# A change to a kernel

A Trainium2 kernel in raw Bass. Each change is traced through the code before it is run; then its result is given, and at the end why.

## The inputs

From the reference program:

~~~python
D_MODEL = 1024
BATCH = 1
SEQ = 256
DEPTH = 2
MEM_LEN = 256
EPS = 1e-6
CONV_A_WIDTH = D_MODEL // 2
CONV_A_KERNEL = 31
DIL_PATTERNS = ((128, 1), (512, 4), (2048, 16))
DIL_GROUPS = len(DIL_PATTERNS)
DIL_HEADS = 4
DIL_HEAD_DIM = 64
DIL_WIDTH = DIL_GROUPS * DIL_HEADS * DIL_HEAD_DIM
DIL_OUT = DIL_HEADS * DIL_HEAD_DIM
BLOCK = 128
SC_WIDTH = D_MODEL // 2
SC_KERNEL = 3
N_BRANCH = 3
OFF_A = 0
OFF_Q = OFF_A + 2 * CONV_A_WIDTH
OFF_K = OFF_Q + DIL_WIDTH
OFF_V = OFF_K + DIL_WIDTH
OFF_CB = OFF_V + DIL_WIDTH
OFF_CC = OFF_CB + SC_WIDTH
OFF_CH = OFF_CC + SC_WIDTH
OFF_G = OFF_CH + SC_WIDTH
N_IN = OFF_G + N_BRANCH * D_MODEL
XATTN_HEADS = 4
XATTN_HEAD_DIM = D_MODEL // XATTN_HEADS
D_FF = ((8 * D_MODEL // 3 + 255) // 256) * 256
N_EXPERTS = 8
TOP_K = 2
MOE_FF = 7 * D_MODEL // 2
N_DENSE = (DEPTH + 1) // 2
N_MOE = DEPTH // 2
kernel_name = "hybrid_conv_dilated_shortconv_moe_block"
_drawn_inputs = setup_inputs
def setup_inputs(seed: int = 0) -> dict:
    key = jax.random.key(seed)
    ks = iter(jax.random.split(key, 40))
    def nrm(shape, scale):
        return jax.random.normal(next(ks), shape, jnp.float32) * scale
    def gain(shape):
        return 1.0 + nrm(shape, 0.02)
    L = DEPTH
    return {
        "x": nrm((BATCH, SEQ, D_MODEL), 1.0),
        "mem": nrm((BATCH, MEM_LEN, D_MODEL), 1.0),
        "norm_mix_g": gain((L, D_MODEL)),
        "w_in": nrm((L, D_MODEL, N_IN), D_MODEL ** -0.5),
        "b_in": nrm((L, N_IN), 0.02),
        "a_conv_w": nrm((L, CONV_A_KERNEL, CONV_A_WIDTH), CONV_A_KERNEL ** -0.5),
        "a_conv_b": nrm((L, CONV_A_WIDTH), 0.02),
        "a_ln_g": gain((L, CONV_A_WIDTH)),
        "a_ln_b": nrm((L, CONV_A_WIDTH), 0.02),
        "a_w_out": nrm((L, CONV_A_WIDTH, D_MODEL), CONV_A_WIDTH ** -0.5),
        "b_w_out": nrm((L, DIL_OUT, D_MODEL), DIL_OUT ** -0.5),
        "c_conv_w": nrm((L, SC_KERNEL, SC_WIDTH), SC_KERNEL ** -0.5),
        "c_w_out": nrm((L, SC_WIDTH, D_MODEL), SC_WIDTH ** -0.5),
        "w_o": nrm((L, D_MODEL, D_MODEL), D_MODEL ** -0.5),
        "norm_x_g": gain((L, D_MODEL)),
        "norm_mem_g": gain((L, D_MODEL)),
        "xq_w": nrm((L, D_MODEL, D_MODEL), D_MODEL ** -0.5),
        "xk_w": nrm((L, D_MODEL, D_MODEL), D_MODEL ** -0.5),
        "xv_w": nrm((L, D_MODEL, D_MODEL), D_MODEL ** -0.5),
        "xo_w": nrm((L, D_MODEL, D_MODEL), D_MODEL ** -0.5),
        "norm_ffn_g": gain((L, D_MODEL)),
        "ffn_w1": nrm((N_DENSE, D_MODEL, D_FF), D_MODEL ** -0.5),
        "ffn_w3": nrm((N_DENSE, D_MODEL, D_FF), D_MODEL ** -0.5),
        "ffn_w2": nrm((N_DENSE, D_FF, D_MODEL), D_FF ** -0.5),
        "moe_router": nrm((N_MOE, D_MODEL, N_EXPERTS), D_MODEL ** -0.5),
        "moe_w1": nrm((N_MOE, N_EXPERTS, D_MODEL, MOE_FF), D_MODEL ** -0.5),
        "moe_w3": nrm((N_MOE, N_EXPERTS, D_MODEL, MOE_FF), D_MODEL ** -0.5),
        "moe_w2": nrm((N_MOE, N_EXPERTS, MOE_FF, D_MODEL), MOE_FF ** -0.5),
        "final_g": gain((D_MODEL,)),
    }
def setup_inputs(seed=0):
    import zlib
    import numpy as np
    out = dict(_drawn_inputs(seed))
    spreads = {}
    factors = {'a_ln_b': 2.807,
     'norm_x_g': 5.042,
     'norm_mem_g': 4.225,
     'final_g': 7.495,
     'norm_ffn_g': 3.41}
    for name, (base, spread) in spreads.items():
        noise = np.random.default_rng([zlib.crc32(name.encode()), seed]).standard_normal(out[name].shape)
        drawn = base * np.exp(spread * noise) if base else spread * noise
        out[name] = __import__('jax').numpy.asarray(drawn.astype(out[name].dtype))
    for name, factor in factors.items():
        out[name] = (out[name] * factor).astype(out[name].dtype)
    return out
~~~

## The kernel

This version passes the check below. Parts that the changes do not touch are left out, as marked.

~~~python
import concourse.bass as bass
from concourse import mybir
from contextlib import ExitStack
F32 = mybir.dt.float32
F32R = mybir.dt.float32r
BF16 = mybir.dt.bfloat16
U32 = mybir.dt.uint32
I32 = mybir.dt.int32
ALU = mybir.AluOpType
ACT = mybir.ActivationFunctionType
AX = mybir.AxisListType
P = 128
D = 1024
S = 256
DB = D // P
# ... lines 16 to 19 left out
AB = AW // P
# ... lines 21 to 28 left out
RAW, SPLIT = 6, 3
CW = 2048
NEG = -1e30
PLAN = [("agate", 0), ("aval", 0), ("agate", 1), ("aval", 1)]
# ... lines 33 to 38 left out
AT = {what: c for c, what in enumerate(PLAN)}
IN_BLOCK = {"aval": 0, "agate": 2, "q": 4, "k": 7, "v": 10, "cb": 13, "cc": 15, "ch": 17, "ga": 19, "gb": 23, "gc": 27}
C_FFN = len(PLAN)
HEAD_AT = [10, 13, 16, 19]
OT_AT = 23
CONV_C_AT = {17: (0, 1), 20: (2, 3)}
# ... lines 45 to 57 stand in the diff
UNSCALED = (0, 2, 3)
WIDE = ("q", "k", "cb", "cc", "ch", "gc", "gb", "ga", "wo", "xq", "xo")
GATES = [what for what in PLAN if what[0] in ("gc", "gb", "ga") and what != ("ga", 3)]
G_MIX, G_X, G_MEM, G_FFN, A_CB, A_LG, A_LB, C_CW = 0, 16, 32, 48, 64, 72, 80, 88
def trunk(nc, x_cols, mem_cols, columns, b_in, moe_router, final_g, stream, out):
    with ExitStack() as ctx:
        def sb(name, shape, dt=F32):
            return ctx.enter_context(nc.sbuf_tensor(name, shape, dt))
        def sem(name):
            return ctx.enter_context(nc.semaphore(name))
# ... lines 68 to 70 left out
        h_hl = sb("h_hl", [P, DB, 2, S], F32R)
        act_hl = sb("act_hl", [P, 4096], F32R)
        xT = sb("xT", [P, DB, S])
        memhat = sb("memhat", [P, DB, S])
        U = sb("U", [P, 14720])
        par = sb("par", [P, 4, P])
# ... lines 77 to 79 left out
        rstd = sb("rstd", [P, S])
        router = sb("router", [P, DB, NE])
        small = sb("small", [P, 36])
        psum = ctx.enter_context(nc.psum_tensor("psum", [P, 8, 512], F32))
        bank = [psum[:, i, :] for i in range(8)]
# ... lines 85 to 100 left out
        sq, hf = u(0, DB, S), u(2048, DB, S)
        qT, kT = u(0, 6, S), u(1536, 6, S)
        vtok = u(3072, TB, GROUPS * HEADS * DH)
        apad = u(4608, AB, KA - 1 + S)
        aacc, agate = u(5752, AB, S), u(5752, AB, S)
# ... lines 106 to 124 left out
        sil, gf = u(4096, 2, 512), u(5120, 2, 512)
# ... lines 126 to 168 left out
        lo_ready = sem("lo_ready")
        w_used = sem("w_used")
# ... lines 171 to 177 left out
        x_ready = sem("x_ready")
# ... lines 179 to 181 left out
        ss_done = sem("ss_done")
        rt_ready = sem("rt_ready")
# ... lines 184 to 192 stand in the diff
        gated = sem("gated")
        pads = sem("pads")
# ... lines 195 to 228 left out
        def local(n):
            lay = int(n >= BASE[1])
            return lay, n - BASE[lay]
        def kind(n):
            return PLAN[local(n)[1]][0]
# ... lines 234 to 240 left out
        def x_at(q, pair):
            return (x_ready, 4 * q - 4 + pair + 1) if q else (in_x[pair], 16)
        def used_words(n):
# ... lines 244 to 255 stand in the diff
        def summed(n):
            return wide(n) and kind(n) not in ("wo", "xo")
# ... lines 258 to 262 left out
        def gate_at(lay, what):
            return len(GATES) * lay + GATES.index(what) + 1
# ... lines 265 to 271 stand in the diff
                return x_ready, 12 * lay + (0 if kind(n) == "wo" else 4) + PLAN[c][1] + 1
            dense = [BASE[i] + k for i in range(LAYERS) for k in range(C_FFN) if PLAN[k][0] not in ("wo", "xo")]
            mine = by_vector(n)
            return (out_dve if mine else out_act), sum(1 for m in dense if m <= n and by_vector(m) == mine)
        def norm_bank(q):
            return bank[3 if q == 3 else 7]
        LN_BANK = (5, 6)
        @block.sync
        def _(sp):
            def load(at, src, wait=None, words=CW):
                if wait is not None:
                    sp.wait_ge(lo_ready, wait)
                sp.dma_start(raw[:, at, 0:words], src[:, 0:words]).then_inc(w_raw[at], 16)
            def dense(n):
                load(n % RAW, stream[n], n - RAW + 1 if n >= RAW else None, used_words(n))
            sp.dma_start(par[:, 3, :], columns[:, 3, :]).then_inc(in_gain, 16)
            for n in range(PARTED):
                for i in range(4):
                    words = slice(512 * i, 512 * i + 512)
                    sp.dma_start(raw[:, n, words], stream[n, :, words]).then_inc((in_part[n] + [w_raw[n]])[i], 16)
                if n == 1:
                    sp.dma_start(par[:, 0:3, :], columns[:, 0:3, :]).then_inc(in_par, 16)
            for lay in range(LAYERS):
                b = BASE[lay]
                for c, (what, i) in enumerate(PLAN):
                    n = b + c
                    if c == RAW:
                        if lay == 0:
                            sp.dma_start(memhat[:], mem_cols).then_inc(in_mem, 16)
                            sp.dma_start(router[:], moe_router[0].rearrange("(k p) e -> p k e", p=P)).then_inc(in_rt, 16)
                        else:
                            sp.wait_ge(hf_ready, 16)
                        sp.dma_start(vbias, b_in[lay:lay + 1, 2560:3328].to_broadcast([P, 768])).then_inc(in_vb, 16)
                    if n >= PARTED:
                        dense(n)
                if lay == 0:
                    f = b + C_FFN
                    dense(f)
                    dense(f + 1)
                    with sp.Fori(0, (FFB - 1) // 2) as i:
                        for c in range(6):
                            n0 = f + 2 + c
                            load(n0 % RAW, stream[bass.ds(6 * i + n0, 1)].rearrange("a p w -> p (a w)"), 6 * i + n0 - RAW + 1)
                    dense(f + 3 * FFB - 1)
            def experts(r):
                first = MOE + NE * PER_E * r
                def fetch(e, c):
                    if isinstance(e, int):
                        n = first + PER_E * e + c
                        dst, done, _ = landed(n)
                        if n < EXTRA:
                            sp.wait_ge(lo_ready, n - RAW + 1)
# ... lines 324 to 442 left out
        def _(act):
# ... lines 444 to 448 left out
            def split(n):
                split_at(*landed(n), n, n - SPLIT + 1 if n >= SPLIT else None, used_words(n))
# ... lines 451 to 462 left out
            def raw_hi(q, pair):
# ... lines 464 to 468 left out
                ins.then_inc(xg_hi_s, 1)
            def norm_hi(q, pairs=range(4)):
                for pair in pairs:
                    act.wait_ge(hf_ready, 4 * q + pair + 1)
                    act.activation(h_hl[:, 2 * pair:2 * pair + 2, 0, :], hf[:, 2 * pair:2 * pair + 2, :],
                                   ACT.Copy).then_inc(h_hi_s, 1)
            for i in range(4):
                act.dma_start(xT[:, 2 * i:2 * i + 2, :], x_cols[:, 2 * i:2 * i + 2, :]).then_inc(in_x[i], 16)
# ... lines 477 to 488 left out
            for i in range(4):
# ... lines 490 to 495 stand in the diff
                return par[:, 0, 62 * lay + cblock:62 * lay + cblock + 1]
# ... lines 497 to 509 left out
            def post(n):
                lay, c = local(n)
                b = BASE[lay]
                what, i = PLAN[c]
# ... lines 514 to 520 stand in the diff
                        act.wait_ge(pads, 2 * (lay + 1))
                    if what == "ga":
                        act.wait_ge(gated, 8 * lay + i + 1)
                    first, to = halves(n)[0], whole(lay, what, i)
                    if what == "xq":
                        act.activation(to, first, ACT.Copy).then_inc(half_s, 1)
                    else:
                        for k in range(2):
                            ins = act.activation(to[:, k, :], first[:, k, :], ACT.Identity, bias=bias(lay, 2 * blk + k))
                        ins.then_inc(half_s, 1)
                elif (what, i) == ("ga", 3):
                    act.wait_ge(gated, 8 * lay + i + 1)
                    src = bank[2 * (n % 2)]
                    for k in range(2):
                        ins = act.activation(gates[:, 2 * i + k, :], src[:, 256 * k:256 * k + 256], ACT.Sigmoid,
                                             bias=bias(lay, 2 * blk + k))
# ... lines 537 to 591 left out
                if c == AT["xo", 0] and lay:
# ... lines 593 to 613 stand in the diff
                    what, i = PLAN[c]
                    s_, val = taken(n)
                    act.wait_ge(s_, val)
                    act.activation(whole(lay, what, i), whole(lay, what, i), ACT.Sigmoid).then_inc(sig, 1)
# ... lines 618 to 622 left out
                if n == 6:
                    act.wait_ge(mss_done, 1)
                    s_, val = taken(3)
                    act.wait_ge(s_, val)
                    act.activation(rstd[:], bank[7][:, 0:256], ACT.Sqrt, bias=small[:, 32:33]).then_inc(mrt_ready, 1)
# ... lines 628 to 633 left out
                if c == LN_AT[1]:
                    act.wait_ge(ln_st, 2 * lay + 2)
                    act.activation(rstd[:], bank[LN_BANK[1]][:, 0:256], ACT.Sqrt, scale=float(D) / AW,
                                   bias=small[:, 32:33]).then_inc(ln_rt, 1)
                if c == LN_AT[1] + 1:
                    act.wait_ge(ln_y, lay + 1)
                    for k in range(AB):
                        ins = act.activation(asq[:, k, :], aacc[:, k, :], ACT.Silu,
                                             scale=par[:, 3, A_LG + 4 * lay + k:A_LG + 4 * lay + k + 1],
                                             bias=par[:, 3, A_LB + 4 * lay + k:A_LB + 4 * lay + k + 1])
# ... lines 644 to 646 left out
                if c == MEM_AT[0]:
                    for half in range(2):
                        act.wait_ge(mf_ready, 2 * lay + half + 1)
                        act.activation(m_early[:, 4 * half:4 * half + 4, :], hf[:, 4 * half:4 * half + 4, :],
                                       ACT.Copy).then_inc(m_early_s, 1)
# ... lines 652 to 667 stand in the diff
                    for k in range(3):
# ... lines 669 to 672 left out
                    def steps(i, first):
                        for c in range(6):
                            n0 = f + 2 + c
                            if c == 1 and not first:
                                ffn_half(sil[:, 0, :], 0, 6 * i + f, gate_half)
# ... lines 678 to 692 stand in the diff
                    split(f + 3 * FFB - 1)
                    ffn_half(sil[:, 0, :], 0, f + 3 * FFB - 3, gate_half)
# ... lines 695 to 700 left out
                    for i in range(4):
# ... lines 702 to 707 stand in the diff
                        post(n)
                        split(n + SPLIT)
            act.wait_ge(ss_done, 6)
            act.activation(root_t, bank[6][:, 0:2], ACT.Sqrt, bias=small[:, 32:33]).then_inc(rt_ready, 1)
# ... lines 712 to 830 left out
        def _(dve):
# ... lines 832 to 837 left out
            def split_at(src, n, value, words=CW):
                dve.wait_ge(hi_ready, value)
                dve.tensor_tensor(wlo[:, n % SPLIT, 0:words], src[:, 0:words],
                                  whi[:, n % SPLIT, 0:words].bitcast(F32), ALU.subtract).then_inc(lo_ready, 1)
            def split(n):
                split_at(landed(n)[0], n, n + 1, used_words(n))
            def raw_lo(q, pair):
                dve.wait_ge(xg_hi_s, 4 * UNSCALED.index(q) + pair + 1)
                for c in (2 * pair, 2 * pair + 1):
                    ins = dve.scalar_tensor_tensor(xg_lo[:, c, :], xT[:, c, :], par[:, 3, gain(q) + c:gain(q) + c + 1],
                                                   xg_hi[:, c, :].bitcast(F32), op0=ALU.mult, op1=ALU.subtract)
                ins.then_inc(xg_lo_s, 1)
# ... lines 850 to 869 stand in the diff
            settled()
# ... lines 871 to 878 left out
            def split_part(n, i):
                dve.wait_ge(*((hi_ready, n + 1) if i == 3 else (part_hi, 3 * n + i + 1)))
                words = slice(512 * i, 512 * i + 512)
                dve.tensor_tensor(wlo[:, n, words], raw[:, n, words], whi[:, n, words].bitcast(F32), ALU.subtract)\
                   .then_inc(lo_ready if i == 3 else part_lo, 1)
# ... lines 884 to 886 left out
                split_part(0, i)
# ... lines 888 to 893 stand in the diff
                xb = xT[:, 2 * pair:2 * pair + 2, :]
                if wide(n):
                    first, second = halves(n)
                    mine(dve.tensor_tensor(xb, first, xb, ALU.add))
                    settled()
                    dve.tensor_tensor(xb, second, xb, ALU.add).then_inc(x_ready, 1)
                else:
                    dve.tensor_tensor(xb, bank[2 * (n % 2)][:].rearrange("p (a b) -> p a b", a=2), xb, ALU.add)\
                       .then_inc(x_ready, 1)
            taps = [0, 0]
            def conv_a_ops(lay, count):
                for _ in range(count):
                    k, c = divmod(taps[0] - KA * AB * lay, AB)
                    w = par[:, 1 + lay, 4 * k + c:4 * k + c + 1]
                    src = apad[:, c, k:k + S]
# ... lines 909 to 951 left out
            def gate_out(n, k):
                what, i = PLAN[local(n)[1]]
                to = (merged if what == "cout" else gates)[:, 4 * i + 2 * k:4 * i + 2 * k + 2, :]
                return dve.tensor_tensor(to, bank[2 * (n % 2) + k][:].rearrange("p (a b) -> p a b", a=2), to, ALU.mult)
            def add_out(pair):
                to = merged[:, 2 * pair:2 * pair + 2, :]
                dve.tensor_tensor(to, gates[:, 2 * pair:2 * pair + 2, :], to, ALU.add).then_inc(gated, 1)
            def post(n):
# ... lines 960 to 962 left out
                src = narrow(n)
                if c == LN_AT[1] + 2:
# ... lines 965 to 973 stand in the diff
                    dve.tensor_tensor(apad[:, 2 * i:2 * i + 2, KA - 1:], src[:].rearrange("p (a b) -> p a b", a=2),
# ... lines 975 to 981 stand in the diff
                        mine(dve.scalar_tensor_tensor(dst, dst, par[:, 0, col:col + 1], agate[:, 2 * i + k, :],
                                                      op0=ALU.add, op1=ALU.mult))
                elif summed(n):
                    to = whole(lay, what, i)
                    dve.wait_ge(half_s, half_at(n))
                    dve.tensor_tensor(to, halves(n)[1], to, ALU.add).then_inc(out_dve, 1)
                    if what == "ch":
                        s_, val = taken(n)
                        dve.wait_ge(s_, val)
# ... lines 991 to 1076 left out
                if c == LN_AT[1] + 1:
# ... lines 1078 to 1080 left out
                    dve.tensor_tensor(aacc, aacc, rstd[:].unsqueeze(1).to_broadcast([P, AB, S]), ALU.mult).then_inc(ln_y, 1)
                if c in MEM_AT[1:]:
                    half = MEM_AT.index(c) - 1
                    dve.wait_ge(m_early_s, 2 * lay + half + 1)
                    dve.tensor_tensor(m_lo[:, 4 * half:4 * half + 4, :], hf[:, 4 * half:4 * half + 4, :],
                                      m_early[:, 4 * half:4 * half + 4, :].bitcast(F32), ALU.subtract).then_inc(m_lo_s, 1)
                if c == AT["ga", 3]:
                    for pair in range(4):
                        pr = slice(2 * pair, 2 * pair + 2)
                        dve.wait_ge(mg_hi_s, 4 * lay + pair + 1)
                        dve.tensor_tensor(h_hl[:, pr, 1, :], merged[:, pr, :], h_hl[:, pr, 0, :].bitcast(F32), ALU.subtract)\
                           .then_inc(mg_lo_s, 1)
# ... lines 1093 to 1101 stand in the diff
                        mine(dve.tensor_reduce(small[:, 24 + 2 * i:26 + 2 * i],
                                               bank[4 + i][:].rearrange("p (a b) -> p a b", a=2), AX.X, ALU.max))
# ... lines 1104 to 1114 left out
                if c == AT["xv", 3]:
                    for i in range(4):
                        dve.wait_ge(xo_hi_s, 4 * lay + i + 1)
                        dve.tensor_tensor(h_hl[:, 2 * i:2 * i + 2, 1, :], bank[4 + i][:].rearrange("p (a b) -> p a b", a=2),
# ... lines 1119 to 1146 stand in the diff
                dve.wait_ge(silu_s, i + 1)
                dve.tensor_tensor(gf[:, j, :], gf[:, j, :], sil[:, j, :], ALU.mult).then_inc(g_s, 1)
                dve.wait_ge(g_hi_s, i + 1)
# ... lines 1150 to 1162 stand in the diff
                    for k in range(3):
                        post(f - 3 + k)
                        if k < 2:
                            split(f + k)
                    def steps(i, first):
                        for c in range(6):
                            n0 = f + 2 + c
                            if c == 1:
                                ffn_gate(2 * i, 0, f + 1, first)
# ... lines 1172 to 1182 stand in the diff
                    split(f + 3 * FFB - 1)
                    ffn_gate(FFB - 1, 0)
                    ffn_dve(FFB - 1, 0)
# ... lines 1186 to 1192 stand in the diff
                        dve.tensor_tensor(xb, bank[4 + i][:].rearrange("p (a b) -> p a b", a=2), xb, ALU.add)\
                           .then_inc(x_ready, 1)
                        if i:
                            raw_lo(3, i - 1)
# ... lines 1197 to 1202 stand in the diff
                        post(n)
                        if n < MOE - 1:
# ... lines 1205 to 1376 left out
        def _(pe):
            def three(o, st, mv, start, stop, **kw):
                pe.matmul(o, st[0], mv[0], start=start, stop=False, **kw)
                pe.matmul(o, st[0], mv[1], start=False, stop=False, **kw)
                return pe.matmul(o, st[1], mv[0], start=False, stop=stop, **kw)
            def wt(n, k, cols, at, width):
                return tuple(w[:, n % SPLIT, k * cols + at:k * cols + at + width] for w in (whi, wlo))
            def parts(hi, lo, k):
                return hi[:, k, :], lo[:, k, :]
# ... lines 1386 to 1388 left out
            h_parts, xg_parts = (h_hl[:, :, 0, :], h_hl[:, :, 1, :]), (xg_hi, xg_lo)
            h_hi, h_lo = h_parts
# ... lines 1391 to 1397 stand in the diff
                free(n)
                for o in range(2):
                    if o and midway:
                        midway()
                    for k in range(DB):
                        if parts_ready and o == 0 and k % 2 == 0:
                            pe.wait_ge(parts_ready[0], parts_ready[1] + k // 2 + 1)
                        if wide(n):
                            ins = both(bank[2 * (n % 2) + o], wt(n, k, 256, 128 * o, 128), h_hl[:, k, :, :],
                                       k == 0, k == DB - 1)
                        else:
                            ins = three(narrow(n)[:, 256 * o:256 * o + 256], wt(n, k, 256, 128 * o, 128),
                                        parts(*of, k), k == 0, k == DB - 1)
                ins.then_inc(w_used, 1)
            def opening_in(n, q, to, midway=None):
                if n >= PARTED:
                    pe.wait_ge(lo_ready, n + 1)
                for ks in ((0, 1), (2, 3), (4, 5), (6, 7)):
                    part = ks[0] // 2
                    if n < PARTED:
                        pe.wait_ge(*((lo_ready, n + 1) if part == 3 else (part_lo, 3 * n + part + 1)))
                    pe.wait_ge(xg_lo_s, 4 * UNSCALED.index(q) + part + 1)
                    for o in range(2):
                        if o and ks[-1] == DB - 1 and midway:
                            midway()
                        for k in ks:
                            ins = three(to[:, 256 * o:256 * o + 256], wt(n, k, 256, 128 * o, 128), parts(*xg_parts, k),
                                        k == 0 and o == 0, k == DB - 1, skip_group_check=True)
                ins.then_inc(w_used, 1)
# ... lines 1427 to 1468 left out
            def norm(q):
                for pair in range(4):
                    norm_pair(q, pair)
            pe.wait_ge(const, 5)
            for _ in range(16):
                pe.matmul(bank[6][:, 0:P], ident[:], ident[:], start=True, stop=True)
            def scores(lay, h):
# ... lines 1476 to 1481 stand in the diff
                    pe.matmul(bank[4][:, P * g:P * g + P], q_[:, 0:P], k_[:, 0:P], start=True, stop=True)
# ... lines 1483 to 1494 left out
            def weigh(lay, h):
                k = 4 * lay + h
                pe.wait_ge(pT_ready, k + 1)
                if h == 0:
                    s_, val = taken(BASE[lay] + AT["v", 2])
                    pe.wait_ge(s_, val)
# ... lines 1501 to 1509 left out
            def route_pair(pair):
                if pair == 0:
                    pe.wait_ge(in_rt, 16)
                pe.wait_ge(hf_ready, 20 + pair + 1)
# ... lines 1514 to 1526 left out
            for lay in range(LAYERS):
# ... lines 1528 to 1533 stand in the diff
                    for h in range(HEADS):
# ... lines 1535 to 1604 left out
                    elif what == "bout":
# ... lines 1606 to 1615 stand in the diff
                    elif (what, i) == ("wo", 0):
                        chunk_in(n, (mg_lo_s, 4 * lay))
# ... lines 1618 to 1623 left out
                    else:
# ... lines 1625 to 1637 stand in the diff
                    def down(n0, value, steps, j, last=False):
                        pe.wait_ge(lo_ready, value)
                        pe.wait_ge(g_lo_s, steps)
                        for o in range(DB):
                            for k in range(2):
                                hid = tuple(a[j][:, 256 * k:256 * k + 256] for a in (g_hi, g_lo))
                                ins = three(bank[4 + o // 2][:, 256 * (o % 2):256 * (o % 2) + 256],
# ... lines 1645 to 1659 stand in the diff
                        pe.wait_ge(up_raw, 1)
                        for o in range(4):
                            pe.matmul(bank[4 + o][:], zeros[:, 0:P], zeros, start=True, stop=False, skip_group_check=True)
# ... lines 1663 to 1673 stand in the diff
                        steps(i, False)
# ... lines 1675 to 1748 left out
                def up(c, e, o):
                    n0 = first + c
                    half = c % 2
                    pe.wait_ge(lo_ready, PER_E * e + n0 + 1)
                    for k in range(4):
                        tok = tuple(a[:, P * (4 * half + k):P * (4 * half + k) + P] for a in (he_hi, he_lo))
                        ins = three(o, tok, wt(n0, k, 512, 0, 512), half == 0 and k == 0, half == 1 and k == 3)
                    ins.then_inc(w_used, 1)
# ... lines 1757 to 1881 left out
    for lay in range(LAYERS):
# ... lines 1883 to 1885 left out
        for c, (what, i) in enumerate(PLAN):
# ... lines 1887 to 1926 left out
    for lay in range(LAYERS):
# ... lines 1928 to 1952 left out
~~~

## The check

Each version is built for the chip and then run in the instruction-level simulator with its race detector on. The run must end, and the outputs must be finite and agree with the reference within bounds. A version can fail by a data race, a semaphore race, a deadlock, NaN or inf, wrong values, a read of memory that it has not written, or a refusal by the build. The simulator fills memory that was never written with NaN and refuses most reads of bytes that still belong to an earlier tile.

## Change 1, to the kernel above

~~~diff
--- before.py
+++ after.py
@@ -45,13 +45,14 @@
 C_AT = 21
 LN_AT = (29, 30)
 MEM_AT = (32, 33, 35)
-CONV_A_AT = dict(zip(range(3, 28), (6, 6, 6, 4, 6, 6, 6, 3, 4, 6, 4, 6, 9, 3, 0, 6, 5, 0, 5, 6, 3, 6, 6, 6, 6)))
+CONV_A_AT = dict(zip(range(3, 28), (2, 6, 6, 4, 7, 7, 7, 3, 4, 6, 4, 6, 9, 3, 0, 6, 5, 0, 5, 6, 3, 6, 6, 6, 7)))
 BASE = [0, 57 + 3 * FFB]
 WT_BANK, FINAL_BANK = (0, 1, 4, 5), (2, 3, 7, 0)
 ROW_ORDER, ROW_BANK, XT_BANK = (0, 2, 1, 3), (2, 4, 5, 1), (0, 7, 7, 7)
 MOE = BASE[1] + 57
 PER_E = 6 * FSTEPS
 PARTED = 3
+RAW_CHUNKS, RAW_BANK = 6, (0, 2, 1, 3, 0, 2)
 EXTRAS = 3
 EXTRA = MOE + NE * PER_E - EXTRAS
 SUMMED = (0, 1, 2, 3, 4)
@@ -184,9 +185,9 @@
         hf_ready = sem("hf_ready")
         h_hi_s = sem("h_hi_s")
         h_lo_s = sem("h_lo_s")
-        xg_hi_s, xg_lo_s, a_sig, sig, half_s, gate_half, up_half, gate_raw, up_raw, ff_done = (
-            sem(s_) for s_ in ("xg_hi_s", "xg_lo_s", "a_sig", "sig", "half_s", "gate_half", "up_half", "gate_raw", "up_raw",
-                               "ff_done"))
+        xg_hi_s, xg_lo_s, raw_end, sig, half_s, gate_half, up_half, gate_raw, up_raw, ff_part = (
+            sem(s_) for s_ in ("xg_hi_s", "xg_lo_s", "raw_end", "sig", "half_s", "gate_half", "up_half", "gate_raw", "up_raw",
+                               "ff_part"))
         mf_ready, m_early_s, m_hi_s, m_lo_s = sem("mf_ready"), sem("m_early_s"), sem("m_hi_s"), sem("m_lo_s")
         out_act = sem("out_act")
         out_dve = sem("out_dve")
@@ -244,12 +245,12 @@
             return 1024 if local(n)[1] < len(PLAN) and kind(n) == "bout" else CW
         def unscaled(n):
             lay, c = local(n)
-            return 3 * lay in UNSCALED and c < 4
+            return 3 * lay in UNSCALED and c < RAW_CHUNKS
         def wide(n):
             what = PLAN[local(n)[1]]
-            return what[0] in WIDE and what not in (("ga", 3), ("xo", 2), ("xo", 3))
+            return what[0] in WIDE and not unscaled(n) and what not in (("ga", 3), ("xo", 2), ("xo", 3))
         def narrow(n):
-            return bank[(0, 2, 1, 3)[local(n)[1]] if unscaled(n) else 2 * (n % 2)]
+            return bank[RAW_BANK[local(n)[1]] if unscaled(n) else 2 * (n % 2)]
         def halves(n):
             two = psum[:, 2 * (n % 2):2 * (n % 2) + 2, :]
             return two[:, :, 0:256], two[:, :, 256:512]
@@ -265,7 +266,7 @@
         def gain(q):
             return (G_MIX, G_X, G_FFN)[q % 3] + 8 * (q // 3)
         def by_vector(n):
-            return wide(n) or kind(n) in ("agate", "aval", "v", "cout", "bout", "aout")
+            return wide(n) or unscaled(n) or kind(n) in ("v", "cout", "bout", "aout")
         def taken(n):
             lay, c = local(n)
             if kind(n) in ("wo", "xo"):
@@ -490,6 +491,7 @@
                 squares(0, i)
             for i in range(4):
                 split_part(2, i)
+            split(3)
             root(0)
             act.wait_ge(in_par, 16)
             def bias(lay, cblock):
@@ -514,7 +516,7 @@
                 act.wait_ge(w_used, n + 1)
                 if what in IN_BLOCK:
                     blk = IN_BLOCK[what] + i
-                if what == "agate" and unscaled(n):
+                if unscaled(n):
                     pass
                 elif summed(n):
                     if what == "ch":
@@ -593,21 +595,21 @@
                     before_root()
                 if c == AT["xo", 3] and lay == 0:
                     before_root()
+                    split(b + C_FFN + 2)
                     root(2)
-                    split(b + C_FFN + 2)
-                    norm_hi(2)
             def after_split(n):
                 lay, c = local(n)
-                if unscaled(n) and PLAN[c][0] == "agate":
-                    i = PLAN[c][1]
+                if unscaled(n) and PLAN[c][0] in ("agate", "q"):
+                    what, i = PLAN[c]
                     s_, val = taken(n)
                     act.wait_ge(s_, val)
                     for k in range(2):
-                        to = agate[:, 2 * i + k, :]
-                        ins = act.activation(to, to, ACT.Sigmoid, bias=bias(lay, 2 * (IN_BLOCK["agate"] + i) + k))
-                    ins.then_inc(a_sig, 1)
-                if unscaled(n) and c < 2:
-                    norm_hi(3 * lay, (2 * c, 2 * c + 1))
+                        to = (agate if what == "agate" else qT)[:, 2 * i + k, :]
+                        ins = act.activation(to, to, ACT.Sigmoid if what == "agate" else ACT.Identity,
+                                             bias=bias(lay, 2 * (IN_BLOCK[what] + i) + k))
+                    ins.then_inc(raw_end, 1)
+                if unscaled(n) and c < 4:
+                    norm_hi(3 * lay, (c,))
                 if PLAN[c][0] == "xo" and lay == 0 and PLAN[c][1] < 3:
                     squares(2, PLAN[c][1])
                 if wide(n) and PLAN[c] in GATES:
@@ -652,16 +654,19 @@
             def ffn_half(to, at, used, done):
                 act.wait_ge(w_used, used)
                 act.activation(to.rearrange("p (a b) -> p a b", a=2), psum[:, at:at + 2, 0:256], ACT.Copy).then_inc(done, 1)
-            def ffn_act(i, j):
+            def ffn_act(i, j, first=False):
                 act.wait_ge(gate_raw, i + 1)
                 act.activation(sil[:, j, :], sil[:, j, :], ACT.Silu).then_inc(silu_s, 1)
                 act.wait_ge(g_s, i + 1)
+                if first:
+                    act.wait_ge(ff_part, 1)
                 act.activation(g_hi[j], gf[:, j, :], ACT.Copy).then_inc(g_hi_s, 1)
             for lay in range(LAYERS):
                 b = BASE[lay]
                 for n in range(b + SPLIT, b + C_FFN):
                     post(n - SPLIT)
-                    split(n)
+                    if n > b + SPLIT:
+                        split(n)
                     after_split(n - SPLIT)
                 if lay == 0:
                     f = b + C_FFN
@@ -678,15 +683,18 @@
                             if c == 2:
                                 if not first:
                                     ffn_half(gf[:, 0, :], 2, 6 * i + f + 1, up_half)
-                                ffn_act(2 * i, 0)
-                            if c == 4:
+                                ffn_act(2 * i, 0, first)
+                            if c == 4 and not first:
                                 ffn_half(sil[:, 1, :], 0, 6 * i + f + 3, gate_half)
                             if c == 5:
-                                ffn_half(gf[:, 1, :], 2, 6 * i + f + 4, up_half)
+                                if not first:
+                                    ffn_half(gf[:, 1, :], 2, 6 * i + f + 4, up_half)
                                 ffn_act(2 * i + 1, 1)
                             if c or not first:
                                 split_at(raw[:, n0 % RAW, :], w_raw[n0 % RAW], 16 * i + 16 * (n0 // RAW + 1), n0,
                                          6 * i + n0 - SPLIT + 1)
+                            if first and c < 4:
+                                norm_hi(2, (c,))
                     steps(0, True)
                     with act.Fori(1, (FFB - 1) // 2) as i:
                         steps(i, False)
@@ -702,6 +710,7 @@
                         squares(3, i)
                     before_root()
                     split(BASE[1] + 2)
+                    split(BASE[1] + 3)
                     root(3)
                 else:
                     for n in range(MOE - SPLIT, MOE):
@@ -850,20 +859,29 @@
             def reciprocal_root(q):
                 dve.wait_ge(rt_ready, q + 1)
                 mine(dve.reciprocal(rstd[:], rstd[:]))
-            def normalise(q, parts, pairs=range(4)):
+            def scaled(q, pair):
                 settled()
-                pairs = list(pairs)
-                for pair in pairs + [pairs[-1] + 1]:
-                    if pair in pairs:
-                        for c in (2 * pair, 2 * pair + 1):
-                            ins = dve.scalar_tensor_tensor(hf[:, c, :], xT[:, c, :], par[:, 3, gain(q) + c:gain(q) + c + 1],
-                                                           rstd[:], op0=ALU.mult, op1=ALU.mult)
-                        ins.then_inc(hf_ready, 1)
-                    if pair > pairs[0] and parts:
-                        dve.wait_ge(h_hi_s, 4 * q + pair)
-                        pr = slice(2 * pair - 2, 2 * pair)
-                        dve.tensor_tensor(h_hl[:, pr, 1, :], hf[:, pr, :], h_hl[:, pr, 0, :].bitcast(F32), ALU.subtract)\
-                           .then_inc(h_lo_s, 1)
+                for c in (2 * pair, 2 * pair + 1):
+                    ins = dve.scalar_tensor_tensor(hf[:, c, :], xT[:, c, :], par[:, 3, gain(q) + c:gain(q) + c + 1],
+                                                   rstd[:], op0=ALU.mult, op1=ALU.mult)
+                ins.then_inc(hf_ready, 1)
+            def scaled_lo(q, pair):
+                dve.wait_ge(h_hi_s, 4 * q + pair + 1)
+                pr = slice(2 * pair, 2 * pair + 2)
+                dve.tensor_tensor(h_hl[:, pr, 1, :], hf[:, pr, :], h_hl[:, pr, 0, :].bitcast(F32), ALU.subtract)\
+                   .then_inc(h_lo_s, 1)
+            def normalise(q, pairs):
+                for pair in pairs:
+                    scaled(q, pair)
+                    if pair > pairs[0]:
+                        scaled_lo(q, pair - 1)
+                scaled_lo(q, pairs[-1])
+            def one_pair(q, c):
+                scaled(q, c)
+                if c:
+                    scaled_lo(q, c - 1)
+                if c == 3:
+                    scaled_lo(q, 3)
             dve.wait_ge(const, 5)
             mine(dve.tensor_scalar(ban[:, 0, :], dist, 0.0, NEG, ALU.is_lt, ALU.mult))
             mine(dve.tensor_scalar(ban[:, 1, :], dist, float(P), NEG, ALU.is_gt, ALU.mult))
@@ -888,6 +906,7 @@
             for n in range(1, PARTED):
                 for i in range(4):
                     split_part(n, i)
+            split(3)
             reciprocal_root(0)
             dve.wait_ge(in_par, 16)
             def residual(n, lay, pair):
@@ -965,9 +984,10 @@
                     dve.wait_ge(a_hi_s, lay + 1)
                     dve.tensor_tensor(a_lo, asq, a_hi.bitcast(F32), ALU.subtract).then_inc(a_lo_s, 1)
                 dve.wait_ge(w_used, n + 1)
-                if what == "agate" and unscaled(n):
+                if unscaled(n) and what != "aval":
                     settled()
-                    dve.tensor_tensor(agate[:, 2 * i:2 * i + 2, :], src[:].rearrange("p (a b) -> p a b", a=2),
+                    dve.tensor_tensor((agate if what == "agate" else qT)[:, 2 * i:2 * i + 2, :],
+                                      src[:].rearrange("p (a b) -> p a b", a=2),
                                       rstd[:].unsqueeze(1).to_broadcast([P, 2, S]), ALU.mult).then_inc(out_dve, 1)
                 elif what == "aval":
                     dve.wait_ge(pads, 2 * (lay + 1))
@@ -975,7 +995,7 @@
                                       rstd[:].unsqueeze(1).to_broadcast([P, 2, S]), ALU.mult).then_inc(out_dve, 1)
                     s_, val = taken(n)
                     dve.wait_ge(s_, val)
-                    dve.wait_ge(a_sig, 2 * lay + i + 1)
+                    dve.wait_ge(raw_end, 4 * lay + i + 1)
                     for k in range(2):
                         dst = apad[:, 2 * i + k, KA - 1:]
                         col = 62 * lay + 2 * (IN_BLOCK[what] + i) + k
@@ -1093,9 +1113,9 @@
                 if c == AT["wo", 3] + 1:
                     dve.wait_ge(m_lo_s, 2 * lay + 2)
                     reciprocal_root(3 * lay + 1)
-                    normalise(3 * lay + 1, True, (0, 1))
+                    normalise(3 * lay + 1, (0, 1))
                 if c == AT["wo", 3] + 2:
-                    normalise(3 * lay + 1, True, (2, 3))
+                    normalise(3 * lay + 1, (2, 3))
                 if c == AT["xv", 0]:
                     for i in range(4):
                         dve.wait_ge(xs_done, 4 * lay + i + 1)
@@ -1119,28 +1139,26 @@
                                           h_hl[:, 2 * i:2 * i + 2, 0, :].bitcast(F32), ALU.subtract).then_inc(xo_lo_s, 1)
                 if c == AT["xo", 3] and lay == 0:
                     raw_lo(2, 3)
+                    split(b + C_FFN + 2)
                     reciprocal_root(2)
-                    normalise(2, True, (0, 1))
-                    split(b + C_FFN + 2)
-                    normalise(2, True, (2, 3))
             def ffn_gate(i, j, used=None, first=False):
                 to = sil[:, j, :].rearrange("p (a b) -> p a b", a=2)
                 if first:
                     dve.wait_ge(w_used, used)
-                    ins = dve.tensor_tensor(to, bank[4][:].rearrange("p (a b) -> p a b", a=2),
+                    ins = dve.tensor_tensor(to, bank[0 if j else 4][:].rearrange("p (a b) -> p a b", a=2),
                                             rstd[:].unsqueeze(1).to_broadcast([P, 2, S]), ALU.mult)
                 else:
-                    dve.wait_ge(gate_half, i)
+                    dve.wait_ge(gate_half, i - 1)
                     ins = dve.tensor_tensor(to, psum[:, 0:2, 256:512], to, ALU.add)
                 ins.then_inc(gate_raw, 1)
             def ffn_dve(i, j, used=None, first=False):
                 to = gf[:, j, :].rearrange("p (a b) -> p a b", a=2)
                 if first:
                     dve.wait_ge(w_used, used)
-                    ins = dve.tensor_tensor(to, bank[5][:].rearrange("p (a b) -> p a b", a=2),
+                    ins = dve.tensor_tensor(to, bank[2 if j else 5][:].rearrange("p (a b) -> p a b", a=2),
                                             rstd[:].unsqueeze(1).to_broadcast([P, 2, S]), ALU.mult)
                 else:
-                    dve.wait_ge(up_half, i)
+                    dve.wait_ge(up_half, i - 1)
                     ins = dve.tensor_tensor(to, psum[:, 2:4, 256:512], to, ALU.add)
                 ins.then_inc(up_raw, 1)
                 dve.wait_ge(up_raw, i + 1)
@@ -1150,13 +1168,14 @@
                 dve.tensor_tensor(g_lo[j], gf[:, j, :], g_hi[j].bitcast(F32), ALU.subtract).then_inc(g_lo_s, 1)
             def after_split(n):
                 lay, c = local(n)
-                if unscaled(n) and c < 2:
-                    normalise(3 * lay, True, (2 * c, 2 * c + 1))
+                if unscaled(n) and c < 4:
+                    one_pair(3 * lay, c)
             for lay in range(LAYERS):
                 b = BASE[lay]
                 for n in range(b + SPLIT, b + C_FFN):
                     post(n - SPLIT)
-                    split(n)
+                    if n > b + SPLIT:
+                        split(n)
                     after_split(n - SPLIT)
                 if lay == 0:
                     f = b + C_FFN
@@ -1172,11 +1191,13 @@
                             if c == 2:
                                 ffn_dve(2 * i, 0, f + 2, first)
                             if c == 4:
-                                ffn_gate(2 * i + 1, 1)
+                                ffn_gate(2 * i + 1, 1, f + 3, first)
                             if c == 5:
-                                ffn_dve(2 * i + 1, 1)
+                                ffn_dve(2 * i + 1, 1, f + 4, first)
                             if c or not first:
                                 split_at(raw[:, n0 % RAW, :], n0, 6 * i + n0 + 1)
+                            if first and c < 4:
+                                one_pair(2, c)
                     steps(0, True)
                     with dve.Fori(1, (FFB - 1) // 2) as i:
                         steps(i, False)
@@ -1186,7 +1207,7 @@
                     split(BASE[1])
                     for i in range(4):
                         if i < 3:
-                            dve.wait_ge(ff_done, i + 1)
+                            dve.wait_ge(ff_part, i + 2)
                         else:
                             dve.wait_ge(w_used, BASE[1])
                         xb = xT[:, 2 * i:2 * i + 2, :]
@@ -1197,6 +1218,7 @@
                     raw_lo(3, 3)
                     split(BASE[1] + 1)
                     split(BASE[1] + 2)
+                    split(BASE[1] + 3)
                     reciprocal_root(3)
                 else:
                     for n in range(MOE - SPLIT, MOE):
@@ -1391,7 +1413,7 @@
             def free(n):
                 lay, c = local(n)
                 if c >= 4:
-                    s_, val = taken(n - 2)
+                    s_, val = taken(n - 4 if unscaled(n) else n - 2)
                     pe.wait_ge(s_, val)
             def chunk_in(n, parts_ready=None, midway=None, of=h_parts):
                 pe.wait_ge(lo_ready, n + 1)
@@ -1476,6 +1498,7 @@
                 if h == 0:
                     s_, val = taken(BASE[lay] + AT["k", 2])
                     pe.wait_ge(s_, val)
+                    pe.wait_ge(raw_end, 4 * lay + 4)
                 for g in range(GROUPS):
                     c, p0 = 2 * g + h // 2, 64 * (h % 2)
                     q_, k_ = qT[p0:p0 + 64, c, :], kT[p0:p0 + 64, c, :]
@@ -1528,6 +1551,8 @@
                 b = BASE[lay]
                 for c, (what, i) in enumerate(PLAN):
                     n = b + c
+                    if c == 2:
+                        norm(3 * lay)
                     if n == 7:
                         pe.wait_ge(msq_sum, 4)
                         stat(msq[:, 0:DB:2, :], DB // 2).then_inc(mss_done, 1)
@@ -1606,10 +1631,10 @@
                         pe.wait_ge(o_lo_s, lay + 1)
                         chunk_out(n, o_hi, o_lo, 2, mean_sum if c == LN_AT[0] + 1 else None)
                     elif c == 0 or n < PARTED:
-                        opening_in(n, 3 * lay, narrow(n), (lambda: norm(3 * lay)) if c == 1 else None)
+                        opening_in(n, 3 * lay, narrow(n))
                     elif unscaled(n):
-                        chunk_in(n, midway=(lambda: norm(3 * lay)) if c == 1 else None, of=xg_parts)
-                    elif c == 4:
+                        chunk_in(n, of=xg_parts)
+                    elif c == RAW_CHUNKS:
                         chunk_in(n, (h_lo_s, 12 * lay))
                     elif c == LN_AT[1] + 1:
                         chunk_in(n, midway=square_sum)
@@ -1625,13 +1650,23 @@
                         chunk_in(n)
                 if lay == 0:
                     f = b + C_FFN
+                    def raw_up(n0, bk, last=False):
+                        pe.wait_ge(lo_ready, n0 + 1)
+                        for j, pair in enumerate((3, 0, 1, 2) if last else range(4)):
+                            for o in range(2):
+                                for k in (2 * pair, 2 * pair + 1):
+                                    ins = three(bank[bk][:, 256 * o:256 * o + 256], wt(n0, k, 256, 128 * o, 128),
+                                                parts(*xg_parts, k), j == o == k % 2 == 0, j == 3 and k % 2 == 1,
+                                                skip_group_check=True)
+                            if last and j == 0:
+                                ins.then_inc(ff_part, 1)
+                        ins.then_inc(w_used, 1)
                     def up(n0, value, bk, evicted, count, first=False):
                         pe.wait_ge(lo_ready, value)
-                        if not first:
-                            pe.wait_ge(evicted, count)
+                        pe.wait_ge(evicted, count)
                         for o in range(2):
                             for k in range(DB):
-                                if first and bk == 0 and o == 0 and k % 2 == 0:
+                                if first and o == 0 and k % 2 == 0:
                                     pe.wait_ge(h_lo_s, 8 + k // 2 + 1)
                                 ins = both(bank[bk + o], wt(n0, k, 256, 128 * o, 128), h_hl[:, k, :, :], k == 0, k == DB - 1)
                         ins.then_inc(w_used, 1)
@@ -1645,15 +1680,10 @@
                                             wt(n0, k, D, P * o, P), hid, False, False,
                                             skip_group_check=True)
                             if last and o % 2 and o < DB - 1:
-                                ins.then_inc(ff_done, 1)
+                                ins.then_inc(ff_part, 1)
                         ins.then_inc(w_used, 1)
                     opening_in(f, 2, bank[4], lambda: norm(2))
-                    pe.wait_ge(lo_ready, f + 2)
-                    for o in range(2):
-                        for k in range(DB):
-                            ins = three(bank[5][:, 256 * o:256 * o + 256], wt(f + 1, k, 256, 128 * o, 128),
-                                        parts(*xg_parts, k), k == 0, k == DB - 1)
-                    ins.then_inc(w_used, 1)
+                    raw_up(f + 1, 5)
                     def clear():
                         pe.wait_ge(z_ready, 1)
                         pe.wait_ge(gate_raw, 1)
@@ -1663,11 +1693,13 @@
                     def steps(i, first):
                         for j in (1, 2):
                             c = 3 * (j - 1)
-                            opening = first and j == 1
-                            up(f + 2 + c, 6 * i + f + 3 + c, 0, gate_raw, 2 * i + j, opening)
-                            up(f + 3 + c, 6 * i + f + 4 + c, 2, up_raw, 2 * i + j, opening)
-                            if opening:
+                            if first and j == 1:
+                                raw_up(f + 2, 0)
+                                raw_up(f + 3, 2, True)
                                 clear()
+                            else:
+                                up(f + 2 + c, 6 * i + f + 3 + c, 0, gate_raw, 2 * i + j, first)
+                                up(f + 3 + c, 6 * i + f + 4 + c, 2, up_raw, 2 * i + j)
                             down(f + 4 + c, 6 * i + f + 5 + c, 2 * i + j, (j - 1) % 2)
                     steps(0, True)
                     with pe.Fori(1, (FFB - 1) // 2) as i:
~~~

### Trace

**Step 1. Hunks in order.**
- `CONV_A_AT`: new tap counts. `RAW_CHUNKS, RAW_BANK = 6, (0, 2, 1, 3, 0, 2)` are added.
- Semaphores: `a_sig` becomes `raw_end`, and `ff_done` becomes `ff_part`.
- `unscaled` covers c < 6. `wide` excludes unscaled chunks, `narrow` uses `RAW_BANK`, and `by_vector` includes unscaled chunks.
- ACT: `split(3)` before `root(0)`. `post` passes on all unscaled chunks. The layer-0 tail does `split(f+2)` before `root(2)`. `after_split` also biases q. `norm_hi` takes one pair per chunk. The first FFN step uses no halves, and `ffn_act` waits on `ff_part`. `split(BASE[1] + 3)` comes before `root(3)`.
- DVE: `normalise` is broken into `scaled`, `scaled_lo` and `one_pair`. The same splits move ahead of `reciprocal_root`. `post` writes q scaled by `rstd`. The FFN gate and up for j=1 read banks 0 and 2 in the first step. The residual waits `ff_part`, i + 2.
- PE: `free` uses n-4 for raw chunks, `scores` waits `raw_end`, and `norm(3*lay)` runs at c == 2. Chunk 6 waits `h_lo_s`. `raw_up` is new.

**Step 2. Conv taps.** The changed entries are 6→2, three 6→7 and the last 6→7, which is -4+3+1 = 0. The total is unchanged.

**Step 3. Is `raw_end` counted correctly?** The final wait `4 * lay + 4` fits two agate and two q chunks, so c=4 and 5 should be q0 and q1; the full PLAN is left out. ACT increments in the order agate0, agate1, q0, q1. The aval wait `4 * lay + i + 1` gives 1 and 2 in layer 0, and 5 and 6 in layer 1. These match.

**Step 4. Banks of chunks 4 to 7.** FFB is 2816/256 = 11, so BASE[1] = 90, which is even, and n%2 = c%2.
- c=4 writes bank 0 after taken(c0).
- c=5 writes bank 2 after taken(c1).
- c=6 is wide on banks 0 and 1 and waits taken(c4). The `out_dve` count there includes c2, which frees bank 1.
- c=7 is wide on banks 2 and 3 and waits taken(c5), which includes c3.

Those four chunks are in order.

**Step 5. Could the memory root overwrite `rstd` under q?** At n == 6, ACT writes `rstd` after `taken(3)`, yet DVE now reads `rstd` for chunks 4 and 5. ACT has already run `after_split(5)`, where `s_, val = taken(n)` and `act.wait_ge(s_, val)` cover DVE's read for chunk 5. That earlier ACT wait closes the question.

**Step 6. Does the early `split(3)` deadlock in layer 0?** ACT `split(3)` needs `w_used` ≥ 1, which chunk 0 gives. Chunk 0 needs split 0 and the xg parts, not `rstd`. PE reaches `norm(0)` at c == 2 after chunk 1. DVE `split(3)` needs `hi_ready` 4. There is no cycle. At the FFN entry, `split(f+2)` needs `w_used` ≥ f, which chunk f-1 gives. `opening_in(f)` then runs `norm(2)` from squares issued before that split.

**Step 7. Norm bank in layer 0 against raw chunks.** `norm_bank(0)` is bank 7, while raw chunks use banks 0 to 3. With c=3 ready early, PE may write bank 3 before `root(0)` has read bank 7. The banks differ, so no conflict arises.

**Step 8. Norm bank in layer 1.** `return bank[3 if q == 3 else 7]` gives bank 3 for q=3. `RAW_BANK[3]` is also 3, and `unscaled(93)` is true because 3 is in `UNSCALED`. What now orders ACT's read in `root(3)` before PE's write in chunk 93?
- PE: chunks 90 (bank 0) and 91 (bank 2), then `norm(3)` into bank 3, then chunk 92 (bank 1), then chunk 93 into bank 3 with start at k == 0.
- Waits of chunk 93: `chunk_in` waits `lo_ready` ≥ 94. `free(n)` waits only for `c >= 4`. The call `chunk_in(n, of=xg_parts)` has no `parts_ready`.
- `lo_ready` 94 comes from DVE `split(BASE[1] + 3)`, now placed before `reciprocal_root(3)`. That DVE instruction waits `hi_ready` 94.
- `hi_ready` 94 comes from ACT `split(BASE[1] + 3)`, placed before `root(3)`.

Thus no part of chunk 93's chain contains `root(3)`. Before the change, `split(93)` on DVE followed `post(90)`, and so followed `reciprocal_root(3)`, which waits `rt_ready`; that carried the order. `n > b + SPLIT` now drops that loop split.

**Step 9. Could another wait restore it?** Chunk 92's `lo_ready` 93 was already ahead of the root. The split of 93 needs `w_used` ≥ 91, which is chunk 90 and precedes even `norm(3)`. Norm waits concern squares, produced before `root(3)`. The body of `root` and PE lines 1535 to 1604 are left out. The former can only read the norm's bank, since the sum has no other place, and a special wait for c=3 in the latter is not visible. In time, chunk 92's 48 matmuls probably let the read finish, but elapsed time is not an order. The Trainium skill's PSUM page says two engines must be kept apart per bank × quadrant by a semaphore; here the very same bytes, columns 0 to 255 of bank 3, are overwritten.

**Step 10. FFN counts.** The first step adds no halves. For i=1, block 2 waits `gate_half` 1, matching ACT's first increment, and block 3 waits 2. PE `up(f+5)` waits `gate_raw` 2, which follows DVE's read of bank 0 for block 1, and `up(f+6)` waits `up_raw` 2 in the same way. `ff_part` is 1 from `raw_up`, and `down` adds three more to reach 4; the residual waits 2, 3, 4. These agree.

**Step 11. `g_hi` over the xg parts.** ACT waits `ff_part` 1, set after pair 3 is read by `raw_up(f+3)`. For j=1, `g_s` 2 requires `w_used` f+4, after all xg reads. Whether `g_hi[0]` and `g_lo[0]` lie only in pair 3 depends on left-out alias lines. The `lo_ready` f+4 that `raw_up(f+3)` needs comes at c == 1, before `ffn_act` at c == 2, so there is no cycle.

**Step 12. Weighing.** The counts, banks and waits elsewhere hold. The bank 3 overlap between `root(3)`'s read and chunk 93's write exists on every schedule as an unordered pair, and a race detector should report it. The values themselves would probably come out right, so the forecast is a data race rather than wrong values. The residual doubt is in the unseen `root` and PE lines.

Verdict before the run: it fails with a data race (chance of passing: 17 in 100).

### Result

The version failed with a data race.

~~~text
PsumBankConflict: PSUM bank conflict (core 0): PE WRITE(psum) and the earlier Activation READ(psum) both use PSUM bank 3, partitions 0-31, and nothing orders them: the earlier instruction is Activation instruction #340 and engine PE is only synchronized with Activation instructions through #339.
Prior Instruction I-2181 : ACT Activation wait:S[ss_done]>=4 out=[dt.float32@rstd_set:[[256, 128], [1, 256]]] in=[dt.float32@psum_set+1536:[[4096, 128], [1, 256]], dt.float32@small_set+32:[[36, 128], [1, 1]], 1, 0] func=ActivationFunctionType.Sqrt  update:S[rt_ready]++1
Current Instruction I-9941 :  PE Matmult wait:S[lo_ready]>=94 out=[dt.float32@psum_set+1536:[[4096, 128], [1, 256]]] in=[dt.float32r@act_hl_set:[[4096, 128], [1, 256]], dt.float32r@whi_set:[[6144, 128], [1, 128]]] start_tensor_calc=True stop_tensor_calc=False tile_size=(128, 128) tile_position=(0, 0) 
~~~

## Trying a fix

Step 8 found it: I-2181, signalling `rt_ready`, is `root(3)` reading bank 3; I-9941, waiting `lo_ready` 94, is chunk 93 overwriting it. PE needs the fourth `rt_ready` increment before that chunk. A wait in `free` supplies it and keeps the early splits; other raw chunks avoid their norm bank.

~~~diff
--- before.py
+++ after.py
@@ -1413,4 +1413,6 @@
             def free(n):
                 lay, c = local(n)
+                if lay and c == 3:
+                    pe.wait_ge(rt_ready, 4)
                 if c >= 4:
                     s_, val = taken(n - 4 if unscaled(n) else n - 2)
~~~

Roots 0 to 3 bring `rt_ready` to 4, and later increments follow them on ACT, so the wait orders the bank 3 read before chunk 93. `root(3)` needs `norm(3)`, issued before chunk 92, and splits whose latest `w_used` need is 91, so no cycle arises. Layer 0 shares most of the new order and ran clean; a fault peculiar to layer 1, hidden until now, is the main doubt. Chance of passing: 86 in 100.

The patched version deadlocked.

~~~text
DeadlockException: Deadlock detected!
simulate(): machine quiescent with 22 timeline(s) still parked — deadlock:
  core 0 I-10092: parked on SemWait { wait: SyncWait { sync_type: semaphore, id: 110, ant_name: Some("lo_ready"), wait_mode: sem_ge_imm, wait_value: Some(97), wait_reg: None }, receive_overhead_ns: 12 }
  core 0 I-1400: parked on SemWait { wait: SyncWait { sync_type: semaphore, id: 138, ant_name: Some("sq_ready"), wait_mode: sem_ge_imm, wait_value: Some(17), wait_reg: None }, receive_overhead_ns: 35 }
  core 0 I-1402: parked on DeviceAcquire { device: Engine { engine: Pool, component: WAIT_STAGE }, role: OTHER, parts: DeviceParts { mask: 65535, mode: 0 } }
  core 0 I-1404: parked on DeviceAcquire { device: Engine { engine: Pool, component: WAIT_STAGE }, role: OTHER, parts: DeviceParts { mask: 65535, mode: 0 } }
[cut]
~~~

### A second try, on top of the first

The first fault is gone: PE has passed chunk 93, and I-10092 waits `lo_ready` 97 for chunk 96. A second fault shows. With `RAW` 6, SP in layer 1 waits `hf_ready` 16 before issuing `vbias` and loading chunk 96. `one_pair(3, c)` now gives one pair per chunk, so increments 13 to 15 follow splits 93 to 95, and 16 follows split 96 in `after_split(93)`. Split 96 needs SP's load: a cycle. The old code gave 16 after split 94. The message is cut before SP's line. Layer 0 has no such wait. SP needs a count reachable before split 96; 15 is the latest and still follows `reciprocal_root(3)`. Moving DVE's fourth pair would disturb its pairing with ACT. The `vbias` alias is left out; a guard for layer 0's users of its bytes is likely.

~~~diff
--- before.py
+++ after.py
@@ -302,5 +302,5 @@
                             sp.dma_start(router[:], moe_router[0].rearrange("(k p) e -> p k e", p=P)).then_inc(in_rt, 16)
                         else:
-                            sp.wait_ge(hf_ready, 16)
+                            sp.wait_ge(hf_ready, 15)
                         sp.dma_start(vbias, b_in[lay:lay + 1, 2560:3328].to_broadcast([P, 768])).then_inc(in_vb, 16)
                     if n >= PARTED:
~~~

Increment 15 needs only split 95, whose load SP issues before this wait, so chunk 96 can load and the cycle opens. Increment 16 comes later from the same engine, so the count is not racy. The risk is `vbias` overlapping something that only pair 3 or its neighbours guard; layer 0 issues the same DMA with no wait at all and ran clean, which makes that unlikely. Later layer 1 code has not yet run. Chance of passing: 84 in 100.

The patched version passed the check.

The run confirms both waits together. The `rt_ready` wait was run alone first: it cleared the bank race and then met the deadlock. The lowered `hf_ready` count was not run alone, and the patched version was not run on a chip. It cures both faults: `rt_ready` 4 orders the bank read, and `hf_ready` 15 leaves SP's cycle. It gives up running chunk 93 beside `root(3)`. The wait could also stand under `elif unscaled(n):` if it keeps its condition `lay and c == 3`; without that, chunk 3 in layer 0 would wait for a root whose `norm(3)` PE has not yet issued. Split 95 itself needs `w_used` 93, which chunk 92 gives without any load that SP still holds back. What `vbias` overlaps is in left-out lines and was guessed, so only the passing run supports count 15 as a guard for it.

## Why change 1 failed

The deciding rule, from the Trainium skill's PSUM page, is that two engines on one bank × quadrant need a semaphore order. Before the change the loop's `split(93)` on DVE came after the root, so its increment implied the read.

The second fault's rule is that a wait must not need an increment that is issued behind work which the wait itself holds up. SP's count was safe while `normalise` gave the last two pairs in `after_split(91)`.

A real overlap would raise `PSUM_COLLISION` and could give `root(3)` wrong data; a write that lands before the read would replace the sum it needs. Chunk 92's 48 matmuls likely let the read finish first, so harm from this pair on a chip is unclear (not run).

The trace in hindsight. The forecast of a data race was right, and step 8 decided it. The result settles step 9's doubt about unseen PE lines.

Step 12 is false in "waits elsewhere hold": the first try's run deadlocked on SP's unchanged `hf_ready` wait, which no step traced. A trace of the fourth pair's new place, `after_split(93)`, against chunk 96's load would have found it. The patched version lowers that count and passes.

Steps 3, 4 and 5 rest on the left-out part of `PLAN`, and step 11 on alias lines.

To carry over. When splits move ahead of a root and increments are spread over later chunks, recheck each wait that relied on the old place: whether `lo_ready` still implies the bank's read, and whether a loader's unchanged `hf_ready` wait now needs the chunk it has yet to load.
